# A change to a kernel

A Trainium2 kernel in Tile. Each change is traced through the code before it is run; then its result is given, and at the end why.

## The inputs

From the reference program:

~~~python
D_MODEL = 1024
BATCH = 1
SEQ = 2048
DEPTH = 1
CONV_CH = D_MODEL // 4
CONV_GROUPS = 4
CONV_WIDTH = 31
RET_VDIM = 64
RET_KDIM = RET_VDIM // 2
RET_HEADS = (3 * D_MODEL // 8) // RET_VDIM
RET_CHUNK = 128
ATT_HDIM = 64
ATT_HEADS = (3 * D_MODEL // 8) // ATT_HDIM
DILATED_BRANCHES = ((128, 1), (512, 4), (2048, 16))
ATT_BLOCK = 128
N_BUCKETS = 32
MAX_DISTANCE = 2048
D_FF = 4 * D_MODEL
EPS = 1e-6
ROPE_BASE = 10000.0
NEG_INF = -1e30
RET_W = RET_HEADS * RET_VDIM
ATT_W = ATT_HEADS * ATT_HDIM
MIX_W = CONV_CH + RET_W + ATT_W
IN_SIZES = (2 * CONV_CH, RET_HEADS * RET_KDIM, RET_HEADS * RET_KDIM, RET_W, RET_W, ATT_W, ATT_W, ATT_W)
IN_W = sum(IN_SIZES)
IN_SPLITS = [sum(IN_SIZES[:i + 1]) for i in range(len(IN_SIZES) - 1)]
kernel_name = "hybrid_conv_retention_dilated_attn"
F32 = jnp.float32
_drawn_inputs = setup_inputs
def setup_inputs(seed: int = 0) -> dict:
    key = jax.random.key(seed)
    ks = jax.random.split(key, 15)
    nrm = lambda k, shape: jax.random.normal(k, shape, F32)
    return {
        "x": nrm(ks[0], (BATCH, SEQ, D_MODEL)),
        "norm1_g": 1.0 + 0.02 * nrm(ks[1], (DEPTH, D_MODEL)),
        "w_in": nrm(ks[2], (DEPTH, D_MODEL, IN_W)) * D_MODEL ** -0.5,
        "conv_w": nrm(ks[3], (DEPTH, CONV_WIDTH, CONV_CH)) * CONV_WIDTH ** -0.5,
        "conv_b": 0.02 * nrm(ks[4], (DEPTH, CONV_CH)),
        "conv_g": 1.0 + 0.02 * nrm(ks[5], (DEPTH, CONV_CH)),
        "ret_g": 1.0 + 0.02 * nrm(ks[6], (DEPTH, RET_W)),
        "q_g": 1.0 + 0.02 * nrm(ks[7], (DEPTH, ATT_HDIM)),
        "k_g": 1.0 + 0.02 * nrm(ks[8], (DEPTH, ATT_HDIM)),
        "w_out": nrm(ks[9], (DEPTH, MIX_W, D_MODEL)) * MIX_W ** -0.5,
        "norm2_g": 1.0 + 0.02 * nrm(ks[10], (DEPTH, D_MODEL)),
        "w_ff1": nrm(ks[11], (DEPTH, D_MODEL, D_FF)) * D_MODEL ** -0.5,
        "w_ff2": nrm(ks[12], (DEPTH, D_FF, D_MODEL)) * D_FF ** -0.5,
        "rel_bias": 0.1 * nrm(ks[13], (N_BUCKETS, ATT_HEADS)),
    }
def setup_inputs(seed=0):
    import zlib
    import numpy as np
    out = dict(_drawn_inputs(seed))
    spreads = {}
    factors = {'norm1_g': 3.174,
     'conv_b': 19.315,
     'conv_g': 60.84,
     'ret_g': 7.328,
     'q_g': 8.0,
     'k_g': 8.0,
     'norm2_g': 10.65,
     'rel_bias': 23.417}
    for name, (base, spread) in spreads.items():
        noise = np.random.default_rng([zlib.crc32(name.encode()), seed]).standard_normal(out[name].shape)
        drawn = base * np.exp(spread * noise) if base else spread * noise
        out[name] = __import__('jax').numpy.asarray(drawn.astype(out[name].dtype))
    for name, factor in factors.items():
        out[name] = (out[name] * factor).astype(out[name].dtype)
    return out
~~~

## The kernel

This version passes the check below. Parts that the changes do not touch are left out, as marked.

~~~python
import math
from contextlib import ExitStack, nullcontext
import numpy as np
import concourse.bass as bass
from concourse import mybir
from concourse._compat import with_exitstack
F32 = mybir.dt.float32
F32R = mybir.dt.float32r
I32 = mybir.dt.int32
AF = mybir.ActivationFunctionType
ALU = mybir.AluOpType
AX = mybir.AxisListType
PSUM = bass.MemoryType.PSUM
DRAM = bass.MemoryType.DRAM
P = 128
D = 1024
KT = D // P
S = 2048
NT = S // P
# ... lines 20 to 23 left out
HEADS = 6
W3 = 384
# ... lines 26 to 28 left out
TW = 384
HALF = 1024
GAP = 2
B3 = 6
MW = 1
LATE = 2
AHEAD = 2
WB = 6
UNITS = 24
LAST = 8
# ... lines 39 to 45 stand in the diff
    const = ctx.enter_context(tc.tile_pool(name="const", bufs=1))
    small = ctx.enter_context(tc.tile_pool(name="small", bufs=4))
    dram = ctx.enter_context(tc.tile_pool(name="dram", bufs=1, space=DRAM))
    qkT_d = [[dram.tile([P, 2, CH], F32, name=f"qkT_d{p}_{c}") for c in range(4)] for p in range(3)]
    v_d = dram.tile([S, W3], F32, name="v_d")
# ... lines 51 to 56 stand in the diff
              [dram.tile([P, 1, CH], F32, name=f"hid_d{h}_{j}_3")] for j in range(NP)] for h in range(2)]
    w2s_d = [[dram.tile([P, 2, CH], F32, name=f"w2s_d{j}_{n}") for n in range(2)] for j in range(NP)]
    def load_const(src, shape, name):
        t = const.tile(shape, F32, name=name)
        nc.sync.dma_start(out=t[:], in_=src)
        return t
    ones = const.tile([P, 1], F32, name="ones")
    nc.vector.memset(ones[:], 1.0)
    g1t = load_const(g1, [P, KT], "g1t")
    rstd = const.tile([P, NT], F32, name="rstd")
    rhalf = const.tile([P, NT], F32, name="rhalf")
    power = const.tile([P, 1], F32, name="power")
# ... lines 69 to 71 left out
    def bc(ap, shape, axis):
        return ap.unsqueeze(axis).to_broadcast(shape)
    psA = ctx.enter_context(tc.tile_pool(name="psA", bufs=2, space=PSUM))
    consA = ctx.enter_context(tc.tile_pool(name="consA", bufs=1))
    stage = ctx.enter_context(tc.tile_pool(name="stage", bufs=3))
# ... lines 77 to 86 left out
    def load_a(src, shape, name, pool=consA):
        t = pool.tile(shape, F32, name=name)
        nc.sync.dma_start(out=t[:], in_=src)
        return t
    w_load = [None]
    def split_weights(c0, n, pool, tag):
        hi, lo = [], []
        for k0 in range(0, KT, 2):
            raw = stage.tile([P, 2, 512], F32, tag="raw", name=f"wraw{c0}_{k0}")
            load = nc.sync.dma_start(out=raw[:, :, :n],
                                     in_=w_in[k0 * P:(k0 + 2) * P, c0:c0 + n].rearrange("(u p) c -> p u c", p=P))
            for u in range(2):
                k = k0 + u
                a = pool.tile([P, n], F32R, tag=tag, name=f"whi{c0}_{k}")
                b = pool.tile([P, n], F32R, tag=tag, name=f"wlo{c0}_{k}")
                nc.scalar.activation(out=a[:], in_=raw[:, u, :n], func=AF.Copy, scale=g1t[:, k:k + 1])
                nc.vector.scalar_tensor_tensor(out=b[:], in0=raw[:, u, :n], scalar=g1t[:, k:k + 1],
                                               in1=a[:].bitcast(F32), op0=ALU.mult, op1=ALU.subtract)
                hi.append(a)
                lo.append(b)
# ... lines 107 to 120 stand in the diff
        with behind_weights():
            nc.sync.dma_start(out=xn[:], in_=x[i * P:(i + 1) * P, :])
        return xn
    def split_x(xs, n=KT):
        hh = hp.tile([P, KT, P], F32R, tag="h", name="hh")
        hl = hp.tile([P, KT, P], F32R, tag="h", name="hl")
        for k in range(0, KT, n):
            ks = slice(k, k + n)
            nc.scalar.activation(out=hh[:, ks], in_=xs[:, ks], func=AF.Copy)
            nc.vector.tensor_tensor(out=hl[:, ks], in0=xs[:, ks], in1=hh[:, ks].bitcast(F32), op=ALU.subtract)
        return hh, hl
    def gemm(ps, hs, ws):
        hh, hl = hs
        wh, wl = ws
        for k in range(KT):
            for m, (a, b) in enumerate(((hh, wh), (hh, wl), (hl, wh))):
                nc.tensor.matmul(ps, a[:, k, :], b[k][:], start=(k == 0 and m == 0), stop=(k == KT - 1 and m == 2))
    def bias_bands(b):
        bands = stage.tile([33, TW], F32, tag="raw", name="bands")
        nc.sync.dma_start(out=bands[:], in_=bands_c[:, b, :])
        for h0 in range(0, HEADS, 2):
            bt = stage.tile([P, 2, TW], F32, tag="raw", name="bt")
            for u in range(2):
                pb = psA.tile([P, 512], F32, tag="c", name="pb", bufs=1)
                nc.tensor.matmul(pb[:, :TW], rb[:, h0 + u:h0 + u + 1].to_broadcast([33, P]), bands[:],
                                 start=True, stop=True)
                nc.scalar.activation(out=bt[:, u, :], in_=pb[:, :TW], func=AF.Copy)
            for u in range(2):
# ... lines 149 to 156 stand in the diff
    ident = load_const(ident_c, [P, P], "ident")
    g2t = load_const(g2, [P, KT], "g2t")
    xn_first.append(load_xn(1))
    w_ret = [split_weights(512 + g * W3, W3, wp, "w") for g in range(3)]
    cwt = load_a(conv_w, [P, 2, TAPS], "cwt", cv1)
    cbt = load_a(conv_b, [P, 2], "cbt", cv1)
    cgh = load_a(conv_g, [P, 2], "cgh", cv1)
    nc.vector.tensor_scalar(out=cgh[:], in0=cgh[:], scalar1=0.5, scalar2=None, op0=ALU.mult)
    grp = load_a(groups_c[:, 0:2], [P, 2], "grp", cv1)
    rb = cv1.tile([33, HEADS], F32, name="rb")
# ... lines 167 to 169 left out
    gq = load_a(qk_g[0], [P, 64], "gq")
    gk = load_a(qk_g[1], [P, 64], "gk")
    nc.vector.scalar_tensor_tensor(out=gq[:], in0=gq[:], scalar=-0.125, in1=gk[:],
                                   op0=ALU.mult, op1=ALU.mult)
    decay = load_a(decay_c, [P, 4, HEADS], "decay", cv1)
    causal = load_a(causal_c, [P, P], "causal", cv1)
    blocks4 = load_a(groups_c[:, 2:6], [P, 4], "blocks4", cv1)
    retg = load_a(ret_g, [P, W3], "retg", cv1)
    st8 = cv1.tile([P, 2, 64], F32, name="st8")
    nc.vector.memset(st8[:], 0.0)
    def conv_chunk(c):
        cbuf = cbufs[c]
        accs = [cv1.tile([P, CH], F32, tag=f"acc{j}", name=f"acc{j}")[:] for j in range(2)]
        for w in range(TAPS):
            for j in range(2):
                src = cbuf[:, j, w:w + CH]
                if w == 0:
                    nc.vector.tensor_scalar(out=accs[j], in0=src, scalar1=cwt[:, j, 0:1],
                                            scalar2=cbt[:, j:j + 1], op0=ALU.mult, op1=ALU.add)
                else:
                    nc.vector.scalar_tensor_tensor(out=accs[j], in0=src, scalar=cwt[:, j, w:w + 1],
                                                   in1=accs[j], op0=ALU.mult, op1=ALU.add)
            if w % 2 == 1:
                yield
        for _ in range(2):
            yield
        pm = psA.tile([P, 512], F32, tag="c", name="pm", bufs=1)
# ... lines 197 to 203 left out
        nc.vector.tensor_scalar(out=ms[:], in0=pm[:, 0:16], scalar1=EPS, scalar2=None, op0=ALU.add)
        rc = small.tile([P, 16], F32, tag="rc", name="rc", bufs=2)
        rsqrt(rc[:], ms[:], 16)
        for _ in range(2):
            yield
        for j in range(2):
            pr = psA.tile([P, 512], F32, tag="c", name="pr", bufs=1)
# ... lines 211 to 221 left out
            nc.vector.scalar_tensor_tensor(out=th, in0=th, scalar=1.0, in1=hn,
                                           op0=ALU.add, op1=ALU.mult)
            nc.sync.dma_start(out=mix_d[j][c // 2][:, (c % 2) * CH:(c % 2 + 1) * CH], in_=th)
        yield
    def conv_part(i):
        hs = hq[i]
# ... lines 228 to 230 left out
        nc.vector.tensor_scalar(out=ms[:], in0=ms[:], scalar1=1.0 / D, scalar2=EPS, op0=ALU.mult, op1=ALU.add)
        rsqrt(rstd[:, i:i + 1], ms[:], 1)
        nc.vector.tensor_scalar(out=rhalf[:, i:i + 1], in0=rstd[:, i:i + 1], scalar1=0.5, scalar2=None,
                                op0=ALU.mult)
        ps = psA.tile([P, 512], F32, tag="mm", name="ps")
        gemm(ps[:], hs, w_conv)
        aa = cvp.tile([P, CONV], F32, tag="aa", name="aa")
        nc.scalar.activation(out=aa[:], in_=ps[:, 0:CONV], func=AF.Copy, scale=rhalf[:, i:i + 1])
        th = cvp.tile([P, CONV], F32, tag="th", name="th")
        nc.scalar.activation(out=th[:], in_=ps[:, CONV:2 * CONV], func=AF.Tanh, scale=rhalf[:, i:i + 1])
        last[0] = nc.vector.scalar_tensor_tensor(out=aa[:], in0=th[:], scalar=1.0, in1=aa[:],
                                       op0=ALU.add, op1=ALU.mult)
        yield
        pt = psA.tile([P, 512], F32, tag="pt", name="ptc")
        for j in range(2):
            nc.tensor.transpose(pt[:, j * P:(j + 1) * P], aa[:, j * P:(j + 1) * P], ident[:])
# ... lines 247 to 259 left out
    def retain(i):
# ... lines 261 to 264 left out
        ps = psA.tile([P, 512], F32, tag="mm", name="ps")
        gemm(ps[:, :W3], hs, w_ret[0])
        raw = rp.tile([P, W3], F32, tag="raw", name="rraw")
# ... lines 268 to 280 left out
        ps = psA.tile([P, 512], F32, tag="mm", name="ps")
# ... lines 282 to 287 left out
        ps = psA.tile([P, 512], F32, tag="mm", name="ps")
# ... lines 289 to 296 left out
        pt = psA.tile([P, 512], F32, tag="pt", name="ptr")
# ... lines 298 to 304 left out
        for h in range(HEADS):
            n, c = (P, 0) if h < 4 else (64, 2 * P)
            nc.scalar.activation(out=qm[0:n, h, :], in_=pt[0:n, c:c + P], func=AF.Copy,
                                 scale=blocks4[0:n, h % 4:h % 4 + 1])
# ... lines 309 to 314 left out
        for a, (h0, h1, n) in enumerate(((0, 4, P), (4, 6, 64))):
            sp = psA.tile([P, 512], F32, tag="s", name="rsp")
# ... lines 317 to 356 left out
        ro = rp.tile([P, W3], F32, tag="ro", name="ro", bufs=1)
        last[0] = nc.vector.tensor_tensor(out=ro[:].rearrange("p (h d) -> p h d", h=HEADS),
                                in0=po[:, :W3].rearrange("p (h d) -> p h d", h=HEADS),
                                in1=bc(rr[:], [P, HEADS, 64], 2), op=ALU.mult)
        nc.gpsimd.tensor_tensor(out=ro[:], in0=ro[:], in1=sg[:], op=ALU.mult)
        yield
        pt = psA.tile([P, 512], F32, tag="pt", name="ptr2")
        for p in range(3):
            nc.tensor.transpose(pt[:, p * P:(p + 1) * P], ro[:, p * P:(p + 1) * P], ident[:])
        rm = rp.tile([P, 3, P], F32, tag="rm", name="rm", bufs=1)
        nc.scalar.activation(out=rm[:], in_=pt[:, :W3].rearrange("p (a t) -> p a t", a=3), func=AF.Copy)
# ... lines 368 to 370 left out
        yield
    conv_work = []
    last = [None]
    todo = []
    def some_conv(n):
        while n and conv_work:
            with tc.issue_after(last[0].ins):
                if next(conv_work[0], "end") == "end":
                    conv_work.pop(0)
                else:
                    n -= 1
    conv_of = [conv_part(i) for i in range(NT)]
    ret_of = [retain(i) for i in range(NT)]
    def go(g, taps=0):
        next(g, None)
        some_conv(taps)
    prefetch(0, 4)
    prefetch(1)
# ... lines 389 to 396 left out
    prefetch(2)
    for n in (0, 0, 0, 1):
        go(ret_of[n])
    for i in range(2, NT - 2):
# ... lines 401 to 408 left out
        prefetch(i + 1)
# ... lines 410 to 415 left out
    E2, E1, E0 = ret_of[NT - 3:]
    c1, c0 = conv_of[NT - 2:]
    w_att = []
    def att_weights(g):
        w_att.append(split_weights(1664 + g * W3, W3, wp, "w"))
    prefetch(NT - 1)
    go(c1)
    go(E2)
    go(c0, 1)
# ... lines 425 to 427 left out
    go(c0)
# ... lines 429 to 440 left out
    go(E1)
    go(E0)
    second = ExitStack()
    qkp = second.enter_context(tc.tile_pool(name="qkp", bufs=2, reuse_waits="tile"))
    def att_part(i):
        hs = hq[i]
        qk = []
        ss = small.tile([P, 2 * HEADS], F32, tag="ssq", name="ssq")
        for s in range(2):
# ... lines 450 to 456 stand in the diff
                                    in_=sq[:].rearrange("p (h d) -> p h d", h=HEADS), axis=AX.X, op=ALU.add)
            qk.append(raw)
            yield
        ms = small.tile([P, 12], F32, tag="ms12", name="ms12")
        nc.vector.tensor_scalar(out=ms[:], in0=ss[:], scalar1=1.0 / 64, scalar2=EPS,
                                op0=ALU.mult, op1=ALU.add)
        rq = small.tile([P, 12], F32, tag="rq", name="rq")
        rsqrt(rq[:], ms[:], 12)
        for s in range(2):
            v3 = qk[s][:].rearrange("p (h d) -> p h d", h=HEADS)
            nc.vector.tensor_tensor(out=v3, in0=v3, in1=bc(rq[:, s * HEADS:(s + 1) * HEADS], [P, HEADS, 64], 2),
                                    op=ALU.mult)
            if s == 0:
                nc.vector.tensor_tensor(out=v3, in0=v3, in1=bc(gq[:], [P, HEADS, 64], 1), op=ALU.mult)
# ... lines 471 to 477 stand in the diff
            pt = psA.tile([P, 512], F32, tag="pt", name="ptq")
            for p in range(3):
                nc.tensor.transpose(pt[:, p * P:(p + 1) * P], qk[s][:, p * P:(p + 1) * P], ident[:])
            tt = qkp.tile([P, 3, P], F32, tag="tt", name="tt")
            nc.scalar.activation(out=tt[:], in_=pt[:, :W3].rearrange("p (a t) -> p a t", a=3), func=AF.Copy)
# ... lines 483 to 497 stand in the diff
    go(att_of[0])
    go(att_of[1], 1)
    first.close()
    stk = ExitStack()
    skp = stk.enter_context(tc.tile_pool(name="skp", bufs=1, side="right", reuse_waits="tile"))
    qs = [skp.tile([P, S], F32R, name=f"qs{h}") for h in range(2)]
    khi = [skp.tile([P, S], F32R, name=f"khi{h}") for h in range(2)]
    klo = [skp.tile([P, S], F32R, name=f"klo{h}") for h in range(2)]
    tabp = stk.enter_context(tc.tile_pool(name="tabp", bufs=1, side="right", reuse_waits="tile"))
# ... lines 507 to 516 stand in the diff
        cs = slice(c * CH, (c + 1) * CH)
        for h in range(2):
            raw = stage.tile([P, 2, CH], F32, tag="raw", name="qkraw")
            for u in range(2):
                nc.sync.dma_start(out=raw[u * 64:(u + 1) * 64], in_=qkT_d[p][c][h * 64:(h + 1) * 64])
            def parts(h=h, raw=raw):
                with tc.issue_after(last[0].ins):
                    nc.vector.tensor_copy(out=qs[h][:, cs], in_=raw[:, 0, :])
                    nc.vector.tensor_copy(out=khi[h][:, cs], in_=raw[:, 1, :])
                nc.gpsimd.tensor_tensor(out=qs[h][64:P, cs], in0=raw[64:P, 0, :],
                                        in1=qs[h][64:P, cs].bitcast(F32), op=ALU.subtract)
                nc.gpsimd.tensor_tensor(out=klo[h][:, cs], in0=raw[:, 1, :], in1=khi[h][:, cs].bitcast(F32),
                                        op=ALU.subtract)
            if wait:
                todo.append([wait, parts])
            else:
                parts()
    go(att_of[0])
    for i in range(2, NT):
# ... lines 536 to 546 stand in the diff
    some_conv(100)
    second.close()
    proj.close()
    att = ExitStack()
    lp = att.enter_context(tc.tile_pool(name="lp", bufs=4, side="right", reuse_waits="tile"))
    vp = att.enter_context(tc.tile_pool(name="vp", bufs=4, side="right", reuse_waits="tile"))
    actp = ctx.enter_context(tc.tile_pool(name="actp", bufs=8, reuse_waits="tile"))
    wcp = ctx.enter_context(tc.tile_pool(name="wcp", bufs=WB, reuse_waits="tile"))
    late = ExitStack()
    otp = late.enter_context(tc.tile_pool(name="otp", bufs=2, reuse_waits="tile"))
    cp = late.enter_context(tc.tile_pool(name="cp", bufs=2, reuse_waits="tile"))
    sel = cp.tile([12, 3, P], F32R, tag="sel", name="sel", bufs=1)
    selw = stage.tile([12, 3, P], F32, tag="raw", name="selw")
    nc.sync.dma_start(out=selw[:], in_=sel_c)
    nc.gpsimd.tensor_copy(out=sel[:], in_=selw[:])
    def halves(raw, u, on_pool=False):
        nc.scalar.activation(out=u[:, 0, :], in_=raw, func=AF.Copy)
        sub = nc.gpsimd if on_pool else nc.vector
        sub.tensor_tensor(out=u[:, 1, :], in0=raw, in1=u[:, 0, :].bitcast(F32), op=ALU.subtract)
    def load_mix(k, H, c, pool, wait=0):
        u = pool.tile([P, 2, CH], F32R, tag="act", name=f"mix{k}")
        raw = stage.tile([P, CH], F32, tag="raw", name="mixraw")
# ... lines 569 to 572 left out
        if wait:
            todo.append([wait, behind])
        else:
            halves(raw[:], u)
        return u
    def load_wout(d):
        raw = stage.tile([P, KT, P], F32, tag="raw", name="woraw")
        nc.sync.dma_start(out=raw[:], in_=w_out[d])
        hi = wcp.tile([P, KT, P], F32R, tag="w", name="wohi")
        lo = wcp.tile([P, KT, P], F32R, tag="w", name="wolo")
        nc.scalar.activation(out=hi[:], in_=raw[:], func=AF.Copy)
        nc.vector.tensor_tensor(out=lo[:], in0=raw[:], in1=hi[:].bitcast(F32), op=ALU.subtract)
# ... lines 585 to 592 stand in the diff
        par = turn[0] % 2
        lts = {}
        if one:
            sps = [psA.tile([P, 512], F32, tag=("s", "mm")[par], name="sp")] * 2
        else:
            sps = [psA.tile([P, 512], F32, tag=("s", "mm")[h], name="sp") for h in range(2)]
        for h in range(2):
            sp = sps[h]
# ... lines 601 to 608 stand in the diff
            for u, (qsl, ksl, keys) in enumerate(blocks):
                c0, n = o + u * step, len(keys) * P
                lt = lp.tile([P, 256], F32, tag="lt", name="lt", bufs=14)
                last[0] = nc.vector.tensor_tensor_reduce(out=lt[:, :n], in0=sp[:, c0:c0 + n], in1=tab[:, h, w - n:w],
                                               scale=1.0, scalar=3.0e38, op0=ALU.add, op1=ALU.min,
                                               accum_out=mls[u][:, h:h + 1])
                last_exp[0] = nc.scalar.activation(out=lt[:, :n], in_=lt[:, :n], func=AF.Exp, scale=-1.0,
                                     bias=mls[u][:, h:h + 1], accum_out=mls[u][:, 2 + h:3 + h])
                lts[h, u] = lt
        yield
        if one:
            pts = [psA.tile([P, 512], F32, tag="pt", name="pt")] * 2
        else:
            pts = [psA.tile([P, 512], F32, tag="pt", name="pt") for _ in blocks]
        st = lp.tile([P, 8, P], F32, tag="st", name="st", bufs=2)
        place, users = {}, {}
        for u, (qsl, ksl, keys) in enumerate(blocks):
            nk = len(keys)
            for h in range(2):
                for c, kv in enumerate(keys):
# ... lines 629 to 631 left out
                    if h == 0:
                        users.setdefault(kv, []).append((u, c))
        for u, (qsl, ksl, keys) in enumerate(blocks):
            if u == 0 or not one:
                n = 4 if one else 2 * len(keys)
                src = pts[u][:, :n * P].rearrange("p (a q) -> p a q", q=P)
                if par if one else u == 0:
                    nc.scalar.activation(out=st[:, 4 * u:4 * u + n, :], in_=src, func=AF.Copy)
                else:
                    nc.vector.tensor_copy(out=st[:, 4 * u:4 * u + n, :], in_=src)
        yield
        po = psA.tile([P, 512], F32, tag=("o", "c")[par], name="po", bufs=1)
        order = sorted(users, key=lambda kv: -len(users[kv]))
        for i, kv in enumerate(order):
            use = users[kv]
            u0, n = use[0][0], len(use)
            for h in range(2):
                a = [place[u, h, c] for u, c in use]
                mv = st[:, a[0], :] if n == 1 else st[:, a[0]:a[1] + 1:a[1] - a[0], :]
                nc.tensor.matmul(po[h * 64:(h + 1) * 64, u0 * P:(u0 + n) * P],
# ... lines 652 to 657 stand in the diff
            nc.scalar.activation(out=dst, in_=pv, func=AF.Copy)
        yield
    def combine(p, g, oT):
        ml = cp.tile([P, 4, 3, 4], F32, tag="ml", name="mlq")
        nc.sync.dma_start(out=ml[:], in_=ml_d[p][g * CH:(g + 1) * CH].rearrange("(n k) b c -> k n b c", k=P))
        yield
        nm = ml[:, :, :, 0:2]
        mn = small.tile([P, 4, 2], F32, tag="mn", name="mn")
        nc.vector.tensor_reduce(out=mn[:], in_=nm.rearrange("p n b h -> p n h b"), axis=AX.X, op=ALU.min)
        e = small.tile([P, 4, 3, 2], F32, tag="e", name="e")
        for b in range(3):
            nc.vector.tensor_tensor(out=e[:, :, b, :], in0=mn[:], in1=nm[:, :, b, :], op=ALU.subtract)
        nc.scalar.activation(out=e[:], in_=e[:], func=AF.Exp)
        se = small.tile([P, 4, 3, 2], F32, tag="se", name="se")
        nc.vector.tensor_tensor(out=se[:], in0=e[:], in1=ml[:, :, :, 2:4], op=ALU.mult)
        den = small.tile([P, 4, 2], F32, tag="den", name="den")
        nc.vector.tensor_reduce(out=den[:], in_=se[:].rearrange("p n b h -> p n h b"), axis=AX.X, op=ALU.add)
# ... lines 675 to 677 left out
        whl = cp.tile([P, 4, 2, 6], F32R, tag="whl", name="whl")
        e6 = e[:].rearrange("p n b h -> p n (b h)")
        nc.scalar.activation(out=whl[:, :, 0, :], in_=e6, func=AF.Copy)
        nc.vector.tensor_tensor(out=whl[:, :, 1, :], in0=e6, in1=whl[:, :, 0, :].bitcast(F32), op=ALU.subtract)
        yield
        pt = psA.tile([P, 512], F32, tag="pt", name="ptw") if att_open else bank("ptw")
        for n in range(4):
            nc.tensor.transpose(pt[0:12, n * P:(n + 1) * P],
                                whl[:, n, :, :].bitcast(F32).rearrange("p a w -> p (a w)"), ident[:])
        wT = cp.tile([12, CH], F32R, tag="wT", name="wT", bufs=1)
        nc.scalar.activation(out=wT[:], in_=pt[0:12, :], func=AF.Copy)
        for b in range(3):
            pw = psA.tile([P, 512], F32, tag=("o", "c")[b % 2], name="pw", bufs=1) if att_open else bank("pw")
            nc.tensor.matmul(pw[:], sel[:, b, :], wT[:], start=True, stop=True)
# ... lines 692 to 698 stand in the diff
            x[0] -= 1
        due = [x for x in todo if x[0] <= 0]
        todo[:] = [x for x in todo if x[0] > 0]
        for x in due:
            x[1]()
    def add_combine(delay, p, g, oT, gap=GAP):
        c = combine(p, g, oT)
# ... lines 706 to 712 stand in the diff
        if u:
            next(u)
            flight.append(u)
        if head:
# ... lines 717 to 725 stand in the diff
        ml16 = cp.tile([P, 16, 4], F32, tag="ml16", name="ml16")
        v16t = [None]
# ... lines 728 to 760 stand in the diff
            half, nl = n // 8, n % 8
            vt = vp.tile([P, 4, P], F32, tag="v", name="v1")
            nc.sync.dma_start(out=vt[:, :n + 2 - n0, :], in_=v1[:, n0:n + 2, :])
# ... lines 764 to 770 stand in the diff
            if nl == 6:
                nc.sync.dma_start(out=ml_d[p][half * HALF:(half + 1) * HALF, 0, :]
                                  .rearrange("(n k) c -> k n c", k=P), in_=ml[:])
            tick()
        def quarter(g):
            cs = slice(g % 2 * CH, (g % 2 + 1) * CH)
            return [oT[g // 2][0][:, cs], oT[g // 2][1][:, cs], oT16[:, g * CH:(g + 1) * CH]]
        if p:
            todo.append([1, lambda: build(p, 2)])
            todo.append([4, lambda: build(p, 3)])
        else:
            build(0, 3, B3)
        ml4 = [cp.tile([P, 2, 4, 4], F32, tag="ml4", name="ml4") for _ in range(2)]
        ml1 = [cp.tile([P, 8, 4], F32, tag="ml1", name="ml1") for _ in range(2)]
        for r in range(4):
# ... lines 786 to 788 left out
        for r0 in range(0, 16, 2):
            branch16(r0)
        add_combine(4 if p < 2 else 3, p, 0, quarter(0), GAP if p < 2 else 1)
        add_combine(6 if p < 2 else 5, p, 1, quarter(1), GAP if p < 2 else 1)
        if p < 2:
            todo.append([3, lambda: build(p + 1, 0)])
# ... lines 795 to 803 left out
    def bank(name):
        turn[0] += 1
        tag = ("mm", "s", "pt", "o", "mm", "s", "pt", "c")[turn[0] % 8]
        return psA.tile([P, CH], F32, tag=tag, name=name, bufs=1 if tag in "oc" else 2)
    att_open = True
    mix0, wout0 = [], []
    def ahead(k, d):
        if k is not None:
            mix0.append(load_mix(k, 0, 0, actp, MW))
        if d is not None:
            wout0.append(load_wout(d))
    for p in range(3):
        if p == 2:
            for k in range(7):
                todo.append([8 + 2 * k, lambda k=k: ahead(k, None)])
            todo.append([21, lambda: ahead(None, 0)])
# ... lines 820 to 826 stand in the diff
    att.close()
    stk.close()
    ur = ctx.enter_context(tc.tile_pool(name="ur", bufs=UNITS, side="right", reuse_waits="tile"))
    tp = ctx.enter_context(tc.tile_pool(name="tp", bufs=2, side="right", reuse_waits="tile"))
    ul = None
    def unit4(pool, tag, name, dt=F32R):
        return pool.tile([P, 2, CH], dt, tag=tag, name=name)
    def mm3(ps, w, act, first, last, more=False):
        for m, (a, b) in enumerate(((0, 0), (0, 1), (1, 0))):
            nc.tensor.matmul(ps, w[a], act[b], start=(first and m == 0), stop=(last and m == 2),
                             skip_group_check=more)
    hl = lambda u, cs=slice(None): (u[:, 0, cs], u[:, 1, cs])
    rn = const.tile([P, NT], F32, name="rn")
# ... lines 840 to 844 left out
    def norm_sums(H, c):
        ssum = ssums.pop((H, c))
# ... lines 847 to 850 left out
        nc.vector.tensor_scalar(out=ms[:], in0=pm[:, 0:4], scalar1=1.0 / D, scalar2=EPS,
                                op0=ALU.mult, op1=ALU.add)
# ... lines 853 to 862 left out
    def norm_rows(H, c):
        r = tp.tile([P, CH], F32, tag="ssum", name="rows")
        nc.scalar.activation(out=r[:], in_=rows_of(H, c)[:], func=AF.Copy)
        return r
    def normalise(H, c):
        pr = rows[c] if H else rows_of(H, c)
        for k in range(KT):
# ... lines 870 to 880 left out
    def act_sums(H, kp):
        lo, hi = x1[H, kp], x1[H, kp + 4]
        tt(nc.vector, lo[:, 0, :], lo[:, 1, :], lo[:, 0, :], ALU.subtract)
        t = ur.tile([P, CH], F32, tag="u", name="t2")
        tt(nc.vector, t[:], hi[:, 1, :], lo[:, 0, :], ALU.subtract)
        op_b("T2", kp, t[:])
        tt(nc.vector, lo[:, 1, :], hi[:, 1, :], lo[:, 1, :], ALU.subtract)
# ... lines 888 to 893 left out
    def load_mixed(H, c, k, pool):
        u = unit4(pool, "act" if pool is actp else "u", f"mix{k}")
        raw = stage.tile([P, CH], F32, tag="raw", name="mixraw")
# ... lines 897 to 899 left out
    def out_chunk(H, c, mix, steps):
        cs = slice(c * CH, (c + 1) * CH)
        for d in range(KT):
# ... lines 903 to 905 left out
            else:
                xt = ul.tile([P, CH], F32, tag="v", name="x1")
                nc.sync.dma_start(out=xt[:], in_=xT[d * P:(d + 1) * P, HALF + c * CH:HALF + (c + 1) * CH])
                xt = xt[:]
            ps = bank("psc")
            for k in range(KT):
                mm3(ps[:], (wo[0][:, k, :], wo[1][:, k, :]), hl(mix[k]), k == 0, k == KT - 1)
            tt(nc.vector, xt, xt, ps[:], ALU.add)
# ... lines 914 to 923 left out
    def open_late():
# ... lines 925 to 927 left out
        return ctx.enter_context(tc.tile_pool(name="ul", bufs=LAST, reuse_waits="tile"))
# ... lines 929 to 958 left out
    for H in range(2):
        def load_w1(f):
            raw = stage.tile([P, 2, CH], F32, tag="raw", name="w1raw")
# ... lines 962 to 1043 left out
        def load_acc():
            for d in range(KT):
                t = unit4(ul, "v", f"acc{d}", F32)
                nc.sync.dma_start(out=t[:], in_=x1_d[H][d][:].rearrange("p (c t) -> p c t", c=2))
                acc.append(t)
        def source(name, j):
# ... lines 1050 to 1052 left out
            n, u = {"S2": (0, 0), "S3": (0, 1), "S4": (1, 0), "S1": (1, 1)}[name] if name[0] == "S" else \
                {"B11": (0, 0), "T3": (0, 1), "B21": (1, 0), "B22": (1, 1), "T1": (2, 0), "T2": (2, 1),
                 "T4": (3, 0)}[name]
            return (w2s_d[j] if name[0] == "S" else hid_d[H][j])[n][:, u, :]
        def banks(tags):
            return [psA.tile([P, CH], F32, tag=t, name="pso", bufs=1 if t in "oc" else 2) for t in tags]
        def load_next():
            for d in range(KT):
# ... lines 1061 to 1070 left out
        zb = banks(("pt", "pt", "o", "c"))
        for n, (an, bn, chain, dh, c, done) in enumerate((
# ... lines 1073 to 1075 left out
            if n == 3:
                zb = banks(("pt", "pt", "o", "c"))
            ps = zb if chain else sb
            fresh = n in (0, 1, 3)
            for j in range(NP):
                pool, tag = (stage, "raw") if n == 0 and j < 7 else (ur, "u")
# ... lines 1082 to 1087 left out
                for d in range(4):
                    mm3(ps[d][:], hl(ua, slice(d * P, (d + 1) * P)), hl(ub), fresh and j == 0, j == NP - 1, not fresh)
                if (n, j) in steps:
                    steps[n, j]()
            for d in range(4):
                t = acc[dh + d][:, c, :]
                tt(nc.vector, t, t, ps[d][:], ALU.add)
                if done:
                    nc.sync.dma_start(out=outT[(dh + d) * P:(dh + d + 1) * P,
                                               H * HALF + c * CH:H * HALF + (c + 1) * CH], in_=t)
        if H == 0:
            right_ops(1, ("T3", "T1", "T4", "B22"))
def _shape_constants():
    ident = np.eye(P, dtype=np.float32)
    bands = np.zeros((33, 3, TW), np.float32)
    c = np.arange(TW)
    dist = 255 - c
    valid = (dist >= 0) & (dist <= P)
    for b, dil in enumerate(DILS):
        n = np.clip(dist, 0, P) * dil
        nf = np.maximum(n, 1).astype(np.float32)
        large = 16 + (np.log(nf / np.float32(16)) / np.float32(math.log(128)) * np.float32(16)).astype(np.int32)
        bucket = np.where(n < 16, n, np.minimum(large, 31))
# ... lines 1111 to 1113 left out
    inv = (1.0 / (np.float32(10000.0) ** np.linspace(0, 1, 16, dtype=np.float32))).astype(np.float32)
    ang = (np.arange(S, dtype=np.float32)[:, None] * inv[None, :]).astype(np.float64)
    cos, sin = np.repeat(np.cos(ang), 2, axis=1), np.repeat(np.sin(ang), 2, axis=1)
    sin[:, 0::2] *= -1.0
    ks = 32.0 ** -0.5
    rope = np.stack([np.stack([cos, cos * ks], 1), np.stack([sin, sin * ks], 1)], 1).astype(np.float32)
    lg = np.log(1.0 - 2.0 ** (-5.0 - np.arange(HEADS)))
    j = np.arange(P)[:, None] + 1.0
    decay = np.zeros((P, 4, HEADS), np.float32)
    decay[:, 0] = np.exp(-lg * j)
    decay[:, 1] = np.exp(lg * j)
    decay[:, 2] = np.exp(2 * lg * j) / 64.0
    for p in range(P):
        decay[p, 3, 0] = np.exp(lg[p // 32] * P)
        if p < 64:
            decay[p, 3, 1] = np.exp(lg[4 + p // 32] * P)
    causal = np.triu(np.ones((P, P), np.float32))
    groups = np.zeros((P, 6), np.float32)
    groups[np.arange(P), 2 + np.arange(P) // 32] = 1.0
    groups[:64, 0] = 1.0 / 64
    groups[64:, 1] = 1.0 / 64
    sel = np.zeros((12, 3, P), np.float32)
    for b in range(3):
        for h in range(2):
            sel[[2 * b + h, 6 + 2 * b + h], b, h * 64:(h + 1) * 64] = 1.0
    return ident, bands, rope, decay, causal, groups, sel
def _layout(x, norm1_g, w_in, conv_w, conv_b, conv_g, ret_g, q_g, k_g, w_out, norm2_g, w_ff1, w_ff2, rel_bias):
# ... lines 1141 to 1146 stand in the diff
    a["conv_w"] = conv_w[0].T.reshape(2, P, TAPS).transpose(1, 0, 2)
    a["conv_b"] = conv_b[0].reshape(2, P).T
    a["conv_g"] = conv_g[0].reshape(2, P).T
    a["ret_g"] = np.broadcast_to(ret_g[0][None], (P, W3))
    a["qk_g"] = np.broadcast_to(np.stack([q_g[0], k_g[0]])[:, None], (2, P, 64))
    a["w_out"] = w_out[0].reshape(KT, P, KT, P).transpose(2, 1, 0, 3)
    a["w_ff1"] = w_ff1[0].reshape(KT, P, NF, P).transpose(2, 1, 0, 3)
    a["w_ff2"] = w_ff2[0]
    a["rel_bias"] = rel_bias
# ... lines 1156 to 1158 left out
    return {k: np.ascontiguousarray(v) for k, v in a.items()}
def kernel(**inputs):
# ... lines 1161 to 1164 left out
    arrays = _layout(**{k: np.asarray(v) for k, v in inputs.items()})
    args = [nc.dram_tensor(n, v.shape, mybir.dt.from_np(v.dtype), kind="ExternalInput").ap()
            for n, v in arrays.items()]
    out = nc.dram_tensor("outT", (D, S), F32, kind="ExternalOutput").ap()
    with tile.TileContext(nc, schedule_with_timeline_sim=True) as tc:
        kernel_body(tc, *args, out)
    r = run_bass_kernel_spmd(nc, [arrays], core_ids=[0])
    return np.ascontiguousarray(r.results[0]["outT"].T)[None]
~~~

## The check

Each version is built for the chip and then run in the instruction-level simulator with its race detector on. The run must end, and the outputs must be finite and agree with the reference within bounds. A version can fail by a data race, a semaphore race, a deadlock, NaN or inf, wrong values, a read of memory that it has not written, or a refusal by the build. The simulator fills memory that was never written with NaN and refuses most reads of bytes that still belong to an earlier tile. Tile gives a tile its slot at its first write; tiles of one tag take their slots in the order in which the code first writes them, while other ready work may be reordered; a deadlock over slots is found when the kernel is built. The race detector takes semaphore waits and drains, with what follows from them, as order. Queue order serves between TensorE's matmuls and transposes, except in the row-tile case below; on another engine it does not order a compute instruction's write after an earlier compute instruction's read, whatever the distance. It also counts as data races, when nothing orders them, two engines on one PSUM bank and 32-partition quadrant, reads included; two matmuls from different row tiles of one tiling mode into one bank and quadrant; and two Pool instructions in which different Q7 cores both read or both write the same 16 partitions, the cores being counted from each operand's start partition. A wait on an engine's compute instruction covers its earlier compute instructions. Most reads of SBUF or PSUM bytes last written under another tensor's name are refused, padding included.

## Change 1, to the kernel above

~~~diff
--- before.py
+++ after.py
@@ -39,7 +39,7 @@
 FIRST = 2
 CH = 512
 @with_exitstack
-def kernel_body(ctx, tc, x, xT, w_in, g1, g2, conv_w, conv_b, conv_g, ret_g, qk_g,
+def kernel_body(ctx, tc, x, xT, xP, perm_c, w_in, g1, g2, conv_w, conv_b, conv_g, ret_g, qk_g,
                              w_out, w_ff1, w_ff2, rel_bias, ident_c, bands_c, rope_c, decay_c,
                              causal_c, groups_c, sel_c, outT):
     nc = tc.nc
@@ -51,6 +51,7 @@
     ml_d = [dram.tile([S, 3, 4], F32, name=f"ml_d{p}") for p in range(3)]
     mix_d = [[dram.tile([P, HALF], F32, name=f"mix_d{k}_{h}") for h in range(2)] for k in range(KT)]
     band_d = dram.tile([HEADS * 3, P * TW], F32, name="band_d")
+    tab_d = [[dram.tile([P, 2 * P], F32, name=f"tab_d{b}_{h}") for h in range(HEADS)] for b in range(2)]
     x1_d = [[dram.tile([P, HALF], F32, name=f"x1_d{h}_{d}") for d in range(KT)] for h in range(2)]
     NP = NF // 2
     hid_d = [[[dram.tile([P, 2, CH], F32, name=f"hid_d{h}_{j}_{n}") for n in range(3)] +
@@ -107,14 +108,14 @@
         if c0 > 0:
             w_load[0] = load
         return hi, lo
-    xsrc = xT.rearrange("(k p) t -> p k t", p=P)
+    xsrc = [xT.rearrange("(k p) t -> p k t", p=P), xP.rearrange("(k p) t -> p k t", p=P)]
     def behind_weights():
         return tc.issue_after(w_load[0].ins) if w_load[0] else nullcontext()
-    def load_x(i, n=KT):
+    def load_x(i, n=KT, s=0):
         xs = xp.tile([P, KT, P], F32, tag="xs", name="xs")
         with behind_weights():
             for k in range(0, KT, n):
-                nc.sync.dma_start(out=xs[:, k:k + n, :], in_=xsrc[:, k:k + n, P * i:P * (i + 1)])
+                nc.sync.dma_start(out=xs[:, k:k + n, :], in_=xsrc[s][:, k:k + n, P * i:P * (i + 1)])
         return xs
     def load_xn(i):
         xn = cvp.tile([P, D], F32, tag="xn", name="xn", bufs=1)
@@ -149,8 +150,8 @@
                 nc.sync.dma_start(out=band_d[(h0 + u) * 3 + b].rearrange("(q w) -> q w", w=TW), in_=bt[:, u, :])
     x_first = [load_x(0, 4)]
     hq = {}
-    def prefetch(i, n=KT):
-        hq[i] = split_x(x_first.pop(0) if x_first else load_x(i), n)
+    def prefetch(i, n=KT, s=0):
+        hq[i] = split_x(x_first.pop(0) if x_first else load_x(i, KT, s), n)
     w_conv = split_weights(0, 2 * CONV, cvw, "cw")
     xn_first = [load_xn(0)]
     x_first.append(load_x(1))
@@ -450,7 +451,7 @@
             ps = psA.tile([P, 512], F32, tag="mm", name="ps")
             gemm(ps[:, :W3], hs, w_att[s])
             raw = qkp.tile([P, W3], F32, tag="raw", name="raw", bufs=4)
-            nc.scalar.activation(out=raw[:], in_=ps[:, :W3], func=AF.Copy, scale=rstd[:, i:i + 1])
+            nc.scalar.activation(out=raw[:], in_=ps[:, :W3], func=AF.Copy, scale=rstd_p[:, i:i + 1])
             sq = qkp.tile([P, W3], F32, tag="sqq", name="sqq")
             nc.scalar.activation(out=sq[:], in_=raw[:], func=AF.Square)
             nc.vector.tensor_reduce(out=ss[:, s * HEADS:(s + 1) * HEADS],
@@ -471,7 +472,7 @@
         ps = psA.tile([P, 512], F32, tag="mm", name="ps")
         gemm(ps[:, :W3], hs, w_att[2])
         vt = qkp.tile([P, W3], F32, tag="vt", name="vt")
-        nc.scalar.activation(out=vt[:], in_=ps[:, :W3], func=AF.Copy, scale=rstd[:, i:i + 1])
+        nc.scalar.activation(out=vt[:], in_=ps[:, :W3], func=AF.Copy, scale=rstd_p[:, i:i + 1])
         nc.sync.dma_start(out=v_d[i * P:(i + 1) * P, :], in_=vt[:])
         yield
         for s in range(2):
@@ -483,15 +484,21 @@
             for p in range(3):
                 nc.sync.dma_start(out=qkT_d[p][i // 4][:, s, (i % 4) * P:(i % 4 + 1) * P], in_=tt[:, p, :])
         yield
+    perm = stage.tile([P, P], F32, tag="raw", name="perm")
+    nc.sync.dma_start(out=perm[:], in_=perm_c)
+    pp = psA.tile([P, 512], F32, tag="pt", name="pp")
+    nc.tensor.matmul(pp[:, 0:NT], perm[:], rstd[:], start=True, stop=True)
+    rstd_p = const.tile([P, NT], F32, name="rstd_p")
+    nc.scalar.activation(out=rstd_p[:], in_=pp[:, 0:NT], func=AF.Copy)
     att_of = [att_part(i) for i in range(NT)]
-    prefetch(0)
-    prefetch(1)
+    prefetch(0, KT, 1)
+    prefetch(1, KT, 1)
     go(att_of[0])
     go(E0)
     go(E1)
     go(att_of[1])
     go(E0)
-    prefetch(2)
+    prefetch(2, KT, 1)
     go(att_of[0])
     go(att_of[1], 1)
     go(E0)
@@ -507,10 +514,32 @@
     def band_table(p, b, full):
         w = 2 * P if full else P
         t = tabp.tile([P, 2, w], F32, tag=f"tab{b}", name="tab")
+        raw = stage.tile([P, 2, w], F32, tag="raw", name="tabraw") if b < 2 else t
+        n, m = ((16, 4), (4, 4), (1, P))[b]
         for h in range(2):
             src = band_d[(2 * p + h) * 3 + b][127:127 + P * (TW - 1)].rearrange("(q w) -> q w", w=TW - 1)
-            nc.sync.dma_start(out=t[:, h, :], in_=src[:, 2 * P - w:2 * P])
+            src = src[:, 2 * P - w:2 * P]
+            if b < 2:
+                src = tab_d[b][2 * p + h]
+            nc.sync.dma_start(out=raw[:, h, :], in_=src[:])
+            if b < 2:
+                nc.gpsimd.tensor_copy(out=t[:, h, :].rearrange("p (e y x) -> p e x y", y=n, x=m),
+                                      in_=raw[:, h, :].rearrange("p (e x y) -> p e x y", y=n, x=m))
         return t
+    def order_tables():
+        for b in range(2):
+            n, m = ((16, 4), (4, 4))[b]
+            for h in range(HEADS):
+                src = band_d[h * 3 + b][127:127 + P * (TW - 1)].rearrange("(q w) -> q w", w=TW - 1)[:, 0:2 * P]
+                to = tab_d[b][h][:]
+                if b == 0:
+                    for e in range(0, P, n * m):
+                        nc.sync.dma_start(out=to[e:e + n * m].rearrange("(y x) w -> x y w", y=n),
+                                          in_=src[e:e + n * m].rearrange("(x y) w -> x y w", y=n))
+                else:
+                    for y in range(n):
+                        nc.sync.dma_start(out=to.rearrange("(e y x) w -> y e x w", y=n, x=m)[y],
+                                          in_=src.rearrange("(e x y) w -> y e x w", y=n, x=m)[y])
     def load_tables(p):
         return [band_table(p, b, b < 2) for b in range(3)]
     def build(p, c, wait=0):
@@ -536,11 +565,13 @@
         go(att_of[i], 1)
         go(att_of[i - 1])
         if i + 1 < NT:
-            prefetch(i + 1)
+            prefetch(i + 1, KT, 1)
         go(att_of[i], 1)
         go(att_of[i])
         if i % 4 == 1 and i > 4:
             build(0, i // 4 - 1)
+        if i == 4:
+            order_tables()
         if i == 8:
             tabs = load_tables(0)
     go(att_of[NT - 1])
@@ -585,8 +616,13 @@
         return hi, lo
     turn = [0]
     last_exp = [None]
-    def attend(tab, blocks, vt, mls, dst):
+    def attend(tab, blocks, vt, mls, dst, qview=None):
         w = tab.shape[2]
+        if qview:
+            qt = [lp.tile([P, 2, P], F32R, tag="qt", name="qt", bufs=4) for _ in range(2)]
+            for h in range(2):
+                nc.gpsimd.tensor_copy(out=qt[h][:].rearrange("p u (x b) -> p u x b", b=4), in_=qview(qs[h]))
+        yield
         one = all(len(v) == 1 for _, _, v in blocks)
         step = P if one else 256
         turn[0] += 1
@@ -601,8 +637,9 @@
             o = h * 256 if one else 0
             for u, (qsl, ksl, keys) in enumerate(blocks):
                 c0, n = o + u * step, len(keys) * P
-                nc.tensor.matmul(sp[:, c0:c0 + n], qs[h][:, qsl], khi[h][:, ksl], start=True, stop=False)
-                nc.tensor.matmul(sp[:, c0:c0 + n], qs[h][:, qsl], klo[h][:, ksl], start=False, stop=True)
+                q = qt[h][:, u, :] if qview else qsl(qs[h])
+                nc.tensor.matmul(sp[:, c0:c0 + n], q, ksl(khi[h]), start=True, stop=False)
+                nc.tensor.matmul(sp[:, c0:c0 + n], q, ksl(klo[h]), start=False, stop=True)
         for h in range(2):
             sp = sps[h]
             o = h * 256 if one else 0
@@ -652,6 +689,8 @@
                                  vt[:, kv, h * 64:(h + 1) * 64], mv,
                                  start=(one or i == 0), stop=(one or i == len(order) - 1))
         pv = po[:, 0:2 * P].rearrange("p (u q) -> p u q", u=2)
+        if len(dst.shape) == 4:
+            pv = pv.rearrange("p u (x b) -> p u x b", b=4)
         if one:
             nc.vector.tensor_copy(out=dst, in_=pv)
         else:
@@ -692,7 +731,11 @@
             nc.vector.tensor_tensor(out=oT[b], in0=oT[b], in1=pw[:], op=ALU.mult)
         mo = cp.tile([P, CH], F32, tag="mo", name="mo")
         nc.gpsimd.tensor_tensor(out=mo[:], in0=oT[0], in1=oT[1], op=ALU.add)
-        nc.gpsimd.tensor_tensor(out=mo[:], in0=mo[:], in1=oT[2], op=ALU.add)
+        view = lambda t: t.rearrange("p (a r b) -> p a b r", r=16, b=4)
+        mn = cp.tile([P, CH], F32, tag="mo", name="mn")
+        nc.gpsimd.tensor_tensor(out=mn[:].rearrange("p (a b r) -> p a b r", b=4, r=16), in0=view(mo[:]),
+                                in1=view(oT[2]), op=ALU.add)
+        mo = mn
         nc.sync.dma_start(out=mix_d[5 + p][g // 2][:, (g % 2) * CH:(g % 2 + 1) * CH], in_=mo[:])
     def tick():
         for x in todo:
@@ -706,7 +749,15 @@
         for n in range(3):
             todo.append([delay + n * gap, lambda: next(c, None)])
     flight = []
+    pending = []
     def unit(u):
+        if u:
+            next(u)
+            pending.append(u)
+            if len(pending) == 1:
+                return
+        advance(pending.pop(0) if pending else None)
+    def advance(u):
         head = flight.pop(0) if u is None or len(flight) == AHEAD else None
         if head:
             next(head)
@@ -717,9 +768,11 @@
             next(head)
     def attention(p):
         pc = slice(p * P, (p + 1) * P)
+        if pending:
+            unit(None)
         tab1, tab4, tab16 = load_tables(p) if p else tabs
-        v16 = v_d[:, pc].rearrange("(k r) c -> k r c", r=16)
-        v4 = v_d[:, pc].rearrange("(m k r) c -> r k m c", k=P, r=4)
+        v16 = v_d[:, pc].rearrange("(a r b) c -> b a r c", r=16, b=4)
+        v4 = v_d[:, pc].rearrange("(m x r b) c -> r b x m c", x=32, r=4, b=4)
         v1 = v_d[:, pc].rearrange("(n k) c -> k n c", k=P)
         oT16 = otp.tile([P, S], F32, tag="o16", name="oT16", bufs=1)
         oT = [[otp.tile([P, HALF], F32, tag=f"o{b}", name=f"oT{b}") for b in range(2)] for _ in range(2)]
@@ -728,33 +781,41 @@
         def branch16(r0):
             if r0 % 4 == 0:
                 v16t[0] = vp.tile([P, 4, P], F32, tag="v", name="v16")
-                nc.sync.dma_start(out=v16t[0][:], in_=v16[:, r0:r0 + 4, :])
+                for b in range(4):
+                    nc.sync.dma_start(out=v16t[0][b::4], in_=v16[b][:, r0:r0 + 4, :])
+            view = lambda t: t[:].rearrange("p (a r b) -> p r a b", r=16, b=4)[:, r0:r0 + 2]
             blocks = []
             for r in (r0, r0 + 1):
-                sl = slice(r, r + 16 * P - 15, 16)
+                sl = lambda t, r=r: t[:].rearrange("p (a r b) -> p r a b", r=16, b=4)[:, r]
                 blocks.append((sl, sl, [r % 4]))
             unit(attend(tab16, blocks, v16t[0], [ml16[:, r, :] for r in (r0, r0 + 1)],
-                        oT16[:].rearrange("p (q r) -> p r q", r=16)[:, r0:r0 + 2, :]))
+                        view(oT16), view))
             if r0 == 14:
-                nc.sync.dma_start(out=ml_d[p][:, 2, :].rearrange("(k r) c -> k r c", r=16), in_=ml16[:])
+                dst = ml_d[p][:, 2, :].rearrange("(a r b) c -> b a r c", r=16, b=4)
+                for b in range(4):
+                    nc.sync.dma_start(out=dst[b], in_=ml16[b::4])
             tick()
         def branch4(half, r, ml):
             m0 = 2 * half
             lo0 = max(m0 - 1, 0)
             vt = vp.tile([P, 4, P], F32, tag="v", name="v4")
-            nc.sync.dma_start(out=vt[:, :m0 + 2 - lo0, :], in_=v4[r][:, lo0:m0 + 2, :])
+            for b in range(4):
+                nc.sync.dma_start(out=vt[b::4, :m0 + 2 - lo0, :], in_=v4[r][b][:, lo0:m0 + 2, :])
+            tview = lambda t, m=0: t[:].rearrange("p (m x r b) -> p m r x b", r=4, b=4, x=32)[:, m:m + 2, r]
             blocks = []
             for m in (m0, m0 + 1):
                 lo = max(m - 1, 0)
-                q0 = 512 * m + r
-                blocks.append((slice(q0, q0 + 4 * P - 3, 4), slice(512 * lo + r, q0 + 4 * P - 3, 4),
+                view = lambda t, m0, m1: (t[:, 512 * m0:512 * (m1 + 1)]
+                                          .rearrange("p (x r b) -> p r x b", r=4, b=4)[:, r])
+                blocks.append((lambda t, m=m: view(t, m, m), lambda t, lo=lo, m=m: view(t, lo, m),
                                list(range(lo - lo0, m + 1 - lo0))))
             unit(attend(tab4, blocks, vt, [ml[:, m, r, :] for m in range(2)],
-                        oT[half][1][:].rearrange("p (m q r) -> p m r q", r=4, q=P)[:, :, r, :]))
+                        tview(oT[half][1]), lambda t: tview(t, m0)))
             if r == 3:
                 for m in range(2):
-                    nc.sync.dma_start(out=ml_d[p][(m0 + m) * CH:(m0 + m + 1) * CH, 1, :]
-                                      .rearrange("(k r) c -> k r c", r=4), in_=ml[:, m])
+                    dst = ml_d[p][(m0 + m) * CH:(m0 + m + 1) * CH, 1, :].rearrange("(x r b) c -> b x r c", r=4, b=4)
+                    for b in range(4):
+                        nc.sync.dma_start(out=dst[b], in_=ml[b::4, m])
             tick()
         def branch1(n, ml):
             n0 = max(n - 1, 0)
@@ -764,7 +825,8 @@
             blocks = []
             for nn in (n, n + 1):
                 lo = max(nn - 1, 0)
-                blocks.append((slice(nn * P, (nn + 1) * P), slice(lo * P, (nn + 1) * P),
+                blocks.append((lambda t, nn=nn: t[:, nn * P:(nn + 1) * P],
+                               lambda t, lo=lo, nn=nn: t[:, lo * P:(nn + 1) * P],
                                list(range(lo - n0, nn + 1 - n0))))
             unit(attend(tab1, blocks, vt, [ml[:, nl + u, :] for u in range(2)],
                         oT[half][0][:, nl * P:(nl + 2) * P].rearrange("p (u q) -> p u q", u=2)))
@@ -820,7 +882,7 @@
             todo.append([23, lambda: ahead(None, 1)])
             todo.append([28, lambda: ahead(None, 2)])
         attention(p)
-    while flight:
+    while flight or pending:
         unit(None)
         tick()
     att_open = False
@@ -1141,6 +1203,9 @@
     a = {}
     a["x"] = x[0]
     a["xT"] = x[0].T
+    order = np.arange(S).reshape(-1, 4, 16).transpose(0, 2, 1).reshape(-1)
+    a["xP"] = x[0].T[:, order]
+    a["perm_c"] = np.eye(P, dtype=np.float32)[:, order[:P]]
     a["w_in"] = w_in[0]
     a["g1"] = norm1_g[0].reshape(KT, P).T
     a["g2"] = norm2_g[0].reshape(KT, P).T
~~~

### Trace

1. The diff, in order.
 - Signature: adds `xP`, `perm_c`.
 - DRAM: twelve `tab_d` tiles [128, 256].
 - `load_x`/`prefetch`: a source index `s`, tag "xs".
 - `att_part`: scale from `rstd_p` instead of `rstd`, twice.
 - New `perm` (stage "raw"), `pp` (PSUM "pt"), `rstd_p` (const), and prefetches from `xP`.
 - `band_table`: staging tile `tabraw`, reordering on Pool. `order_tables`: DRAM to DRAM.
 - Loop: `order_tables()` at i == 4.
 - `attend`: `qview`, tag "qt" bufs 4, and an extra `yield` before the scores; operands become callables.
 - `dst` may be 4-D.
 - `combine`: a second "mo" tile `mn`.
 - `unit`: a list `pending`, with `advance` doing the old work.
 - `attention`: drains `pending`; `v16`, `v4`, branch16, branch4 and branch1 get new views; the ml stores split over `b`.
 - Final loop drains `pending`. `_layout` adds `xP`, `perm_c`.

2. Permutation. `reshape(-1, 4, 16).transpose(0, 2, 1)` puts token 64a+16b+r at position 64a+4r+b. `perm_c[k, m]` is 1 where k = order[m], so `pp[m, n]` = rstd[order[m], n]. This matches columns of `xP`, since order repeats per 128 block. Is rstd's column 15 written by then? `c0` is conv_of[15], whose first part holds `rsqrt(rstd[:, i:i + 1], ...)`; `go(c0, 1)` precedes. `perm` is loaded by its DMA and `rstd_p` written by its activation before any `att_part` runs. Closed.

3. Branch 16 order. View "p (a r b) -> p r a b" at fixed r gives index 4a+b, token 16(4a+b)+r: natural order, so its table stays unpermuted (`raw = ... else t`). V: partition 4a+b is written by `v16t[0][b::4]` from `v16[b]`, with v_d row (a r b). Consistent.

4. Branch 4 order. Position 16x+4r+b, with x = 4a+x', holds token 64a+16b+4x'+r, so k = 16a+4b+x' stands at view index 16a+4x'+b. `order_tables` for b == 1 copies source row 16e+4x+y to row 16e+4y+x, with y = x' and x = b. Columns get the same map in `band_table`. It agrees, and V uses the same (x, b) partition order.

5. Branch 1 order. For b == 0, row 4y+x takes source row 16x+y, for e = 0 and 64; columns use e = 0..3. Token 16b+r at 4r+b: agrees. Every row of `tab_d` is written: 2 × 64 rows, or 4 × 32 rows. `order_tables()` at i == 4 precedes `load_tables(0)` at i == 8. The calls of `bias_bands` are left out, so their place before i == 4 is not checked.

6. `combine`: `oT[0]` and `oT[1]` as well as `oT[2]` are in permuted position; `view` takes (a r b) to (a b r), giving token order. `mn` is a separate buffer from `mo`, so nothing overlaps in place. The ml rows go back through `ml_d`: branch16 and branch4 write with (a r b) or (x r b) row order, which is position order, and branch1 does so too. Consistent.

7. Slots under the delay. "qt": two tiles per unit with qview, bufs 4, and at most two such units hold unread copies (one pending, one new). "v": when unit n's `vt` is first written, n-1 is pending and n-2, n-3 are in flight, so four tiles; unit n-4 has had its last part traced. With bufs=4 no cycle. `lt` is still made in the score part only. The extra qt bytes are 4 × 1 KiB; the pool total cannot be formed from the printed lines.

8. `pending` by hand. First call: `next(u1)` runs up to the new `yield`, which stands before `one = all(...)`; pending = [u1]; return. Second: `next(u2)`, pending = [u1, u2], `advance(pending.pop(0))` runs u1's scores. Third: u2's scores run and u3 waits. So after `unit(u_n)` only u_(n-1) has its scores; u_n has at most its qt copies.

9. Does anything directly after `unit(...)` need what u_n's scores write? `mls[u][:, h:h + 1]` comes from `tensor_tensor_reduce(..., accum_out=mls[u]...)`, and `mls[u][:, 2 + h:3 + h]` from the Exp activation. Both stand after the new `yield`. In branch4 with r = 3: `unit(attend(tab4, ..., [ml[:, m, r, :] for m in range(2)], ...))` leaves this unit pending; the next statement is `if r == 3:` with `nc.sync.dma_start(out=dst[b], in_=ml[b::4, m])`. It reads `ml[:, m, 0:4, :]`, whose r = 3 entries (four floats per m) no traced instruction has written.

10. Can something between fill them? `tick()` comes after the DMA, and `advance` was given the previous unit. The tile is `cp.tile([P, 2, 4, 4], ...)`, with no memset, and its writers are the attends alone. Tile orders accesses by the dependencies traced in program order: here the DMA is traced before the writes, so the later scores wait for the DMA as a write after a read. No schedule puts the data under this read.

11. The same at the other two stores. branch16 at r0 = 14: `in_=ml16[b::4]` reads r = 14 and 15, still pending. branch1 at nl = 6: `in_=ml[:]` reads columns 6 and 7, still pending. All three stores are early by one unit; before the change `unit` ran the scores of its own argument at once, which made them right.

12. What do the bytes hold at p = 0? `cp` opens after `second.close()` and `proj.close()`, so its space probably lies on bytes that projection tiles wrote; then the read is of another tensor's bytes and is refused. If nobody wrote them, they are never-written bytes with NaN. Either way the first offence is the DMA's read.

13. Remaining places. `attention(p)` drains `pending` before `load_tables(p)`, so each old table has its last reader traced before its slot turns over. `build(p + 1, 0)` comes 3 ticks after branch16(14), whose scores have run one unit later, so chunk 0 is safe. The timing of the remaining build for chunk 1 is in left-out lines. The DMA slices with partition step 4 step only dim 0. Pool copies start at partition 0, on SBUF operands only, legal for that engine.

14. Weighing. The index maps, the slots and `rstd_p` close. The certain fault is the ml stores of step 9: the extra `yield` with `pending` moves the writes of the last unit behind the DMA that stores them, on every schedule. It is met at the first r = 3, nl = 6 or r0 = 14 store of p = 0, before any combine. The forecast is a refused read of unwritten or foreign bytes.

Verdict before the run: it reads memory that it has not written, or goes out of bounds (chance of passing: 3 in 100).

### Result

The version read memory that it had not written, or went out of bounds.

~~~text
RuntimeError: Attempt to read data for sbuf tensor ml4_6601 (id: 832) accessed memory that's potentially conflicting with
  - whi1664_2_4010 (line 101, id: 500)
~~~

## Trying a fix

Steps 9 to 12 found this fault. The tile being read, `ml4_6601`, is branch4's `ml`, and line 101, `whi1664_2_4010`, is the projection weight that last held its bytes. A repair must trace all three stores after their unit's scores. Hooking them into `attend` keeps the delay.

~~~diff
--- before.py
+++ after.py
@@ -617,5 +617,5 @@
     turn = [0]
     last_exp = [None]
-    def attend(tab, blocks, vt, mls, dst, qview=None):
+    def attend(tab, blocks, vt, mls, dst, qview=None, store=None):
         w = tab.shape[2]
         if qview:
@@ -653,4 +653,6 @@
                                      bias=mls[u][:, h:h + 1], accum_out=mls[u][:, 2 + h:3 + h])
                 lts[h, u] = lt
+        if store:
+            store()
         yield
         if one:
@@ -789,10 +791,10 @@
                 sl = lambda t, r=r: t[:].rearrange("p (a r b) -> p r a b", r=16, b=4)[:, r]
                 blocks.append((sl, sl, [r % 4]))
-            unit(attend(tab16, blocks, v16t[0], [ml16[:, r, :] for r in (r0, r0 + 1)],
-                        view(oT16), view))
-            if r0 == 14:
+            def store():
                 dst = ml_d[p][:, 2, :].rearrange("(a r b) c -> b a r c", r=16, b=4)
                 for b in range(4):
                     nc.sync.dma_start(out=dst[b], in_=ml16[b::4])
+            unit(attend(tab16, blocks, v16t[0], [ml16[:, r, :] for r in (r0, r0 + 1)],
+                        view(oT16), view, store if r0 == 14 else None))
             tick()
         def branch4(half, r, ml):
@@ -810,11 +812,11 @@
                 blocks.append((lambda t, m=m: view(t, m, m), lambda t, lo=lo, m=m: view(t, lo, m),
                                list(range(lo - lo0, m + 1 - lo0))))
-            unit(attend(tab4, blocks, vt, [ml[:, m, r, :] for m in range(2)],
-                        tview(oT[half][1]), lambda t: tview(t, m0)))
-            if r == 3:
+            def store():
                 for m in range(2):
                     dst = ml_d[p][(m0 + m) * CH:(m0 + m + 1) * CH, 1, :].rearrange("(x r b) c -> b x r c", r=4, b=4)
                     for b in range(4):
                         nc.sync.dma_start(out=dst[b], in_=ml[b::4, m])
+            unit(attend(tab4, blocks, vt, [ml[:, m, r, :] for m in range(2)],
+                        tview(oT[half][1]), lambda t: tview(t, m0), store if r == 3 else None))
             tick()
         def branch1(n, ml):
@@ -829,9 +831,10 @@
                                lambda t, lo=lo, nn=nn: t[:, lo * P:(nn + 1) * P],
                                list(range(lo - n0, nn + 1 - n0))))
-            unit(attend(tab1, blocks, vt, [ml[:, nl + u, :] for u in range(2)],
-                        oT[half][0][:, nl * P:(nl + 2) * P].rearrange("p (u q) -> p u q", u=2)))
-            if nl == 6:
+            def store():
                 nc.sync.dma_start(out=ml_d[p][half * HALF:(half + 1) * HALF, 0, :]
                                   .rearrange("(n k) c -> k n c", k=P), in_=ml[:])
+            unit(attend(tab1, blocks, vt, [ml[:, nl + u, :] for u in range(2)],
+                        oT[half][0][:, nl * P:(nl + 2) * P].rearrange("p (u q) -> p u q", u=2),
+                        store=store if nl == 6 else None))
             tick()
         def quarter(g):
~~~

Each store is now traced behind both score writes of its own last unit, after the earlier units' scores, and no tile or byte is added. The store still precedes the combine's load of `ml_d`, at least for the printed delays. Two things could have been hidden: a build in left-out lines that overwrites a chunk which the pending unit still needs, or a wrong view. The printed index maps close, so a pass is likely. Chance of passing: 74 in 100.

The patched version passed the check.

The run confirms that storing after the last unit's scores suffices in the simulator (the patched version was not run on a chip). It cures the fault: all three stores are traced once their data are. The delay and the `qt` copies stay; nothing is given up but each store being traced one `unit` call later. The hunks for `ml16` and `ml1` were not tested alone. The printed code shows no fourth store to mend. The calls of `branch4` and `branch1`, and any `add_combine` beyond the two printed ones, stand in left-out lines; that each store precedes its combine's load there rests on the pass.

## Why change 1 failed

The rule is the check's own: most reads of SBUF or PSUM bytes last written under another tensor's name are refused, this DMA's among them. Tile keeps the traced order of a read and a write of the same bytes, so a write traced later cannot serve an earlier read. Before the change, `unit` ran the scores of its own argument at once, so the store behind it came late enough.

By the code, a chip would be harmed too (not run): the DMA would send stale weight bytes to `ml_d`, and `combine` would take them as minima and sums.

The trace in hindsight. The forecast was right, by the right cause. Steps 8 to 10 decided it. Step 1's "the ml stores split over `b`" is true of branch16 and branch4 alone; branch1's store stays one DMA. Step 12 left two cases open, foreign bytes or never-written ones; the message settles it for `ml4` with a weight tile's bytes. Step 11's stores of `ml16` and `ml1` are not named by the message; the patched version moves both behind their scores. Step 5 left the calls of `bias_bands` unchecked, and step 7 formed no pool total; the patched version's pass supports both. Step 7's claim that unit n-4 is finished can be read off `advance`, whose lines are all printed between the kernel and the diff: it calls `next(head)` twice on the unit it pops. Step 13's chunk 1 rests on left-out build calls; the pass supports that timing as well.

To carry over. When a change delays part of a generator's work, take each statement that is now traced before that part. Check that the bytes it reads are still written by then in traced order, last iteration included, and that the delayed part does not still need the bytes it overwrites.
